# A change to a kernel

A Trainium2 kernel in raw Bass. Each change is traced through the code before it is run; then its result is given, and at the end why.

## The inputs

From the reference program:

~~~python
D_MODEL = 1024
BATCH = 1
SEQ = 512
DEPTH = 1
DEC_BATCH = 8
DEC_SEQ = 8
PAST_LEN = 4096
PAGE_SIZE = 128
EPS = 1e-6
D_FF = ((8 * D_MODEL // 3 + 127) // 128) * 128
GLA_WIDTH = D_MODEL // 2
GLA_HEADS = 4
GLA_DV = GLA_WIDTH // GLA_HEADS
GLA_DK = GLA_DV // 2
GLA_QK_WIDTH = GLA_HEADS * GLA_DK
GLA_GATE_RANK = 16
GLA_TAU = 16.0
GLA_CHUNK = 16
S5_WIDTH = D_MODEL - GLA_WIDTH
S5_P = 16
S5_GROUPS = S5_WIDTH // S5_P
S5_N = 64
S5_DT_MIN = 0.001
S5_DT_MAX = 0.1
MIX_WIDTH = GLA_WIDTH + S5_WIDTH
CROSS_HEADS = 4
CROSS_DH = D_MODEL // CROSS_HEADS
MEM_LEN = 256
IN_SIZES = (GLA_QK_WIDTH, GLA_QK_WIDTH, GLA_WIDTH, GLA_GATE_RANK, GLA_WIDTH, S5_WIDTH)
IN_WIDTH = sum(IN_SIZES)
SPLIT_POINTS = tuple(int(s) for s in np.cumsum(IN_SIZES)[:-1])
kernel_name = "hymba_gla_s5_macaron_decode_step"
~~~

The reference program's inputs, by name, type and shape:

~~~text
x_prompt: float32 [1, 512, 1024]
x_sample: float32 [8, 8, 1024]
state_gla: float32 [1, 8, 4, 64, 128]
state_s5_re: float32 [1, 8, 32, 64]
state_s5_im: float32 [1, 8, 32, 64]
cache_mem_k: float32 [1, 8, 256, 4, 256]
cache_mem_v: float32 [1, 8, 256, 4, 256]
mem_prompt: float32 [1, 256, 1024]
g_ffn1: float32 [1, 1024]
w_ffn1_gu: float32 [1, 1024, 5632]
w_ffn1_down: float32 [1, 2816, 1024]
g_mix: float32 [1, 1024]
w_in: float32 [1, 1024, 2064]
w_gla_gate: float32 [1, 16, 256]
b_gla_gate: float32 [1, 256]
g_gla_out: float32 [1, 128]
s5_lambda_re: float32 [1, 32, 64]
s5_lambda_im: float32 [1, 32, 64]
s5_log_dt: float32 [1, 32]
s5_b_re: float32 [1, 32, 64, 16]
s5_b_im: float32 [1, 32, 64, 16]
s5_c_re: float32 [1, 32, 16, 64]
s5_c_im: float32 [1, 32, 16, 64]
s5_d: float32 [1, 32, 16]
s5_w_glu: float32 [1, 32, 16, 16]
s5_b_glu: float32 [1, 32, 16]
w_out: float32 [1, 1024, 1024]
g_cross: float32 [1, 1024]
g_mem: float32 [1, 1024]
w_cq: float32 [1, 1024, 1024]
w_ckv: float32 [1, 1024, 2048]
w_co: float32 [1, 1024, 1024]
g_ffn2: float32 [1, 1024]
w_ffn2_gu: float32 [1, 1024, 5632]
w_ffn2_down: float32 [1, 2816, 1024]
g_final: float32 [1024]
~~~

## The kernel

This version passes the check below. Parts that the changes do not touch are left out, as marked.

~~~python
import math
from contextlib import ExitStack
import concourse.bass as bass
from concourse import mybir
F32 = mybir.dt.float32
F32R = mybir.dt.float32r
I32 = mybir.dt.int32
ALU = mybir.AluOpType
ACT = mybir.ActivationFunctionType
AX = mybir.AxisListType.X
P = 128
D = 1024
KD = D // P
TP, NB, BT = 512, 8, 8
TS = NB * BT
T = TP + TS
# ... lines 17 to 42 left out
def hymba_kernel(nc, A, O, consts):
    with ExitStack() as ctx:
# ... lines 45 to 50 left out
        def S(name):
            if name not in sems:
                sems[name] = ctx.enter_context(nc.semaphore(name))
            return sems[name]
# ... lines 55 to 77 left out
        gs, us, act = (gua[:, i, :] for i in range(3))
# ... lines 79 to 93 left out
        PS = ctx.enter_context(nc.psum_tensor("PS", [P, 8, 512], F32))
        def bank(b, *dims, at=0, rows=P):
            n = 1
            for d in dims:
                n *= d
            v = PS[0:rows, :, :].rearrange("p b n -> p (b n)")[:, b * 512 + at:b * 512 + at + n]
            if len(dims) == 1:
                return v
            names = "abcd"[:len(dims)]
            return v.rearrange(f"p ({' '.join(names)}) -> p {' '.join(names)}",
                               **{k: d for k, d in zip(names[1:], dims[1:])})
# ... lines 105 to 162 left out
        sig, sog = (view(MM, 1280, T), us), (gs, act)
# ... lines 164 to 197 left out
        A11, A12, S1, S2, S4, A22, S3 = range(7)
# ... lines 199 to 241 left out
        FIRST_UNIT = [0]
# ... lines 243 to 270 left out
        ss, rt, r_ready = S("ss"), S("rt"), S("r_ready")
# ... lines 272 to 293 left out
        def _(e):
# ... lines 295 to 325 left out
            def load(n):
                g, i = blocks[n]
                K, col = g["K"], g["at"][i]
                if n >= 4 and n - 4 in sevens:
                    v = units.index((n - 4) // 2 * 2)
                    e.wait_ge(S("sum_ok"), 4 * v + 4)
# ... lines 332 to 411 left out
        def _(e):
# ... lines 413 to 417 left out
            def sums(m):
                if m > 1:
                    e.wait_ge(acc_ready, 8 * (m - 1))
                e.wait_ge(ss, m)
# ... lines 422 to 429 left out
            TTT, TSC = e.tensor_tensor, e.tensor_scalar
# ... lines 431 to 605 left out
        def _(e):
# ... lines 607 to 629 left out
            def dense_group(gi, xa, xb, ready=None, in_first=None, **kw):
                g = groups[gi]
                first = 0
                if ready or in_first:
                    first = 2
                    dense(g["n0"], 0, g["K"], xa, xb, ready=ready, inside=in_first and (in_first, KD - 3), **kw)
                    dense(g["n0"] + 1, 1, g["K"], xa, xb, **kw)
                for i in range(first, g["n"]):
# ... lines 638 to 641 left out
            def rms(m):
# ... lines 643 to 646 left out
                mean_squares(acc, mean_d, 4).then_inc(ss, 1)
            def spread_roots():
# ... lines 649 to 652 left out
                last.then_inc(ss, 1)
# ... lines 654 to 710 left out
            def unit(v):
                n, first, U = units[v], v in FIRST_UNIT, u_bank(v)
# ... lines 713 to 717 left out
                if first:
# ... lines 719 to 723 left out
                if first:
# ... lines 725 to 728 left out
                product(v, S1, 2, tok_h[:, :, 0, :], tok_l[:, :, 0, :])
# ... lines 730 to 732 left out
                product(v, S2, U, tok_h[:, :, 2, :], tok_l[:, :, 2, :], begins=False)
                e.wait_ge(S("e_ok"), 4 * v + 2)
                product(v, S4, 2, xh[:, hi, hi_t], xl[:, hi, hi_t], begins=False)
# ... lines 736 to 739 left out
                product(v, S3, U, tok_h[:, :, 1, :], tok_l[:, :, 1, :], begins=False)
            def seven_group(i, within=None, each=None):
# ... lines 742 to 744 left out
                for b in range(KD):
# ... lines 746 to 751 left out
                    if within and b == 3:
                        within()
# ... lines 754 to 763 left out
            seven_group(1, within=s5_turn)
# ... lines 765 to 1198 left out
                return last
            def turn_last(i):
                if i == 0:
                    e.wait_ge(ss, 4)
                    e.wait_ge(r_ready, 4)
                turn_out(0, i, i + 1)
                turn_out(1, i, i + 1)
                if i == 2:
                    e.wait_ge(ps_free, seq(len(blocks)) + 1)
                if i >= 2:
                    turn_out(2, i - 2, i - 1)
            n0 = groups[FFN2]["n0"]
            dense(n0, 0, KD, xh, xl, ready=(x_lo, 24), inside=(lambda: rms(3), KD - 3))
            dense(n0 + 1, 1, KD, xh, xl)
            seven_group(2)
            seven_group(3)
            seven_group(4, each=turn_last)
            e.wait_ge(acc_ready, 8 * 3 + KD - 1)
            for j in range(NT):
                mm(bank(1, 1, at=j), acc[:, j * P:(j + 1) * P], mean_d[:, 0:1], start=j == 0, stop=False, skip_group_check=True)
            for j in (0, 1):
                turn_out(j, KD - 2, KD - 1)
            e.wait_ge(sq_ready, 8 * 3 + KD)
            for j in range(NT):
                w = min(P, T - j * P)
                last = mm(bank(1, 1, at=j, rows=w), sq[:, 1, j * P:j * P + w], mean_d[:, 0:1], start=False, stop=True, skip_group_check=True)
            last.then_inc(ss, 1)
            e.wait_ge(ps_free, seq(len(blocks)) + 2)
            turn_out(3, 0, KD - 1)
            for j in (0, 1, 3):
                turn_out(j, KD - 1, KD).then_inc(S("y_tr"), 1)
            e.wait_ge(S("yst_ok"), 1)
            turn_out(2, KD // 2, KD).then_inc(S("y_tr"), 1)
            e.wait_ge(S("yo_d"), 1)
            turn_out(4, 0, KD).then_inc(S("y_tr"), 1)
        @block.scalar
        def _(e):
            mark = Mark(e)
            def conv(n):
                if n >= len(blocks) or n in sevens:
                    return
                K = blocks[n][0]["K"]
                e.wait_ge(raw_in[n % 4], 16 * (n // 4 + 1))
                e.wait_ge(mm_done, seq(n) + 1)
                e.activation(wh[:, n % 2, 0:K * P], raw[:, n % 4, 0:K * P], ACT.Copy).then_inc(w_hi, 1)
            def group(gi, body, hook=None):
                g = groups[gi]
                for i in range(g["n"]):
                    n = g["n0"] + i
                    if hook and i == 0 and gi:
                        hook()
                    if n != 1:
                        conv(n + 2)
                    if n == 0:
                        hook()
                        conv(3)
                    body(i // 2, n, i % 2)
            def norm_in(m, i, par):
                k = i * 2 + par
                if 8 * (m - 1) + k > 1:
                    e.wait_ge(acc_ready, 8 * (m - 1) + k - 1)
                if m == 1 and k == 0:
                    e.wait_ge(S("prep_in"), 10)
                if m < 4:
                    e.activation(chunk(xh, k), chunk(h, k), ACT.Copy,
                                 scale=gains[:, gain_of[m], bass.ds(k, 1)]).then_inc(x_hi, 1)
                e.activation(sq[:, par, :], chunk(h, k), ACT.Square).then_inc(sq_ready, 1)
                if m == 4 and k < KD - 1:
# ... lines 1267 to 1275 stand in the diff
                e.wait_ge(raw_in[units[v] % 4], 16 * (units[v] // 4 + 1))
                if v >= 2:
                    e.wait_ge(S("pr_done"), 7 * v - 11)
# ... lines 1279 to 1291 stand in the diff
                    e.wait_ge(mm_done, seq(n) + 2)
                e.activation(operand(v, S3, 0), sum3, ACT.Copy).then_inc(S("hi_ok"), 1)
                e.wait_ge(raw_in[n % 4], 16 * (n // 4 + 1))
                e.activation(operand(v, A22, 0), raw[:, n % 4, 512:1024].rearrange("p (k n) -> p k n", k=HK),
                             ACT.Copy).then_inc(S("hi_ok"), 1)
            def gained(k, which):
                e.activation(xg[:, k, :], h[:, k, :], ACT.Copy, scale=gains[:, which, k:k + 1]).then_inc(S("xg_ok"), 1)
            def tokens_high(k, base=0):
                kk = k % HK
                if k < HK:
                    e.wait_ge(S("t_sum"), base + kk + 1)
                    e.activation(tok_h[:, kk, 0, :], tok_f[:, kk, 0, :], ACT.Copy).then_inc(S("t_hi"), 1)
                else:
                    e.wait_ge(S("t_sum"), base + HK + 3 * kk + 3)
                    e.activation(tok_h[:, kk, 1:4, :], tok_f[:, kk, 1:4, :], ACT.Copy).then_inc(S("t_hi"), 1)
            def keep(v, done, out, b, **kw):
                e.wait_ge(S("pr_done"), 7 * v + done)
                e.activation(out, bank(b, TH), ACT.Copy, **kw).then_inc(S("e_ok"), 1)
            def unit(v):
                high_last(v)
                if v:
                    e.wait_ge(S("c_ok"), 2 * v - 1)
                keep(v, 1, e1, u_bank(v))
                high_gate(after(v)) if after(v) else conv(units[v] + 2)
                if v:
                    e.wait_ge(S("c_ok"), 2 * v)
                keep(v, 2, e5, 2, scale=-1.0)
                high_sums(after(v)) if after(v) else conv(units[v] + 3)
                keep(v, 4, e2, u_bank(v))
                if v not in FIRST_UNIT:
                    hidden_high(v - 1)
                keep(v, 6, e4, 3)
                e.wait_ge(g_scaled, before(v) + 1)
                e.wait_ge(hid, before(v))
                e.activation(act[:], gs[:], ACT.Silu).then_inc(g_act, 1)
            def hidden_high(v):
                e.wait_ge(hid, before(v) + 1)
                e.activation(yh[:, tile_of(v), :], us[:], ACT.Copy).then_inc(hid_hi, 1)
            def hidden(i, n, par, g):
                if par == 0:
                    e.wait_ge(g_scaled, i + (g["f0"] + 1))
                    e.activation(act[:], gs[:], ACT.Silu).then_inc(g_act, 1)
                else:
                    e.wait_ge(hid, i + (g["f0"] + 1))
                    e.activation(chunk(yh, i), us[:], ACT.Copy).then_inc(hid_hi, 1)
            def second_half_high():
                e.wait_ge(S("kept_ok"), 2)
                for i in range(2):
                    e.activation(xh[:, 2 * i:2 * i + 2, TH:T], kept[i], ACT.Copy).then_inc(S("kept_ok"), 1)
            def seven_group(i):
                for v in range(FIRST_UNIT[i], FIRST_UNIT[i + 1]):
                    unit(v)
                hidden_high(v)
                g = groups[groups.index(seven_groups[i]) + 1]
                for b in range(KD):
                    n = g["n0"] + b
                    if b < KD - 2 or i in (1, 4):
                        conv(n + 2)
                    if i in (0, 2, 3):
                        if b == KD - 3:
                            high_gate(v + 1)
                        elif b == KD - 2:
                            high_sums(v + 1)
                    if i == 1 and b == 2:
                        second_half_high()
                    if i == 4:
                        if b == KD - 1:
                            mark(e.activation(mst[:, 5:6], eps[:], ACT.Sqrt), "act_own")
                        e.wait_ge(ps_free, seq(n) + 3)
# ... lines 1361 to 1664 left out
            e.wait_ge(ss, 5)
# ... lines 1666 to 1671 left out
            e.activation(yo[0:TS, 4, D // 2:D], bank(YB[4] + 1, D // 2, rows=TS), ACT.Copy, scale=yst[0:TS, 0, 4:5]).then_inc(S("yo_a"), 1)
            e.wait_ge(S("yo_a"), 2)
            e.dma_start(O["y_p"][0, 3 * P:4 * P, :], yo[:, 3, :]).then_inc(y_out, 16)
            e.wait_ge(S("yo_a"), 3)
            e.wait_ge(S("yo_d"), 3)
            e.dma_start(O["y_s"].rearrange("b t d -> (b t) d"), yo[0:TS, 4, :]).then_inc(y_out, 16)
            e.wait_ge(s5_out, 16 * 6)
            e.wait_ge(gla_out, 64)
        @block.vector
        def _(e):
            mark = Mark(e)
            TTT, TSC, STT, CP = e.tensor_tensor, e.tensor_scalar, e.scalar_tensor_tensor, e.tensor_copy
            def own(ins):
                mark(ins, "dve_own")
            def point(ins, value):
                ins.then_inc(S("dve_points"), 1)
                e.wait_ge(S("dve_points"), value)
            def conv(n):
                if n >= len(blocks) or n in sevens:
                    return
                K = blocks[n][0]["K"]
                e.wait_ge(w_hi, seq(n) + 1)
                TTT(wl[:, n % 2, 0:K * P], raw[:, n % 4, 0:K * P], wh[:, n % 2, 0:K * P].bitcast(F32), ALU.subtract).then_inc(w_lo, 1)
            def group(gi, body, hook=None, after=None):
                g = groups[gi]
                for i in range(g["n"]):
                    n = g["n0"] + i
                    if hook and i == 0:
                        if not gi:
                            conv(2)
                        hook()
                        if gi:
                            conv(n + 2)
                    e.wait_ge(mm_done, seq(n) + 3)
                    body(i // 2, n, i % 2)
                    if n == 0:
                        conv(3)
                    elif not (hook and i == 0) and n != 1:
                        conv(n + 2)
                    if after:
                        after(i // 2, n, i % 2)
            def halves(b):
                return PS[:, b:b + 2, 0:TH]
            def two(ap):
                return ap.rearrange("p (a t) -> p a t", a=2)
            def norm_in(m, i, par):
                k = i * 2 + par
                if m < 4:
                    e.wait_ge(x_hi, i * 2 + (8 * m + par + 1))
                    STT(chunk(xl, k), chunk(h, k), gains[:, gain_of[m], bass.ds(k, 1)], chunk(xh, k).bitcast(F32),
                        ALU.mult, ALU.subtract).then_inc(x_lo, 1)
            def inverse(root, square, tmp, name):
                own(e.reciprocal(root, root))
                newton(root, square, tmp, name)
            def newton(root, square, tmp, name):
                own(STT(tmp, root, -0.5, root, ALU.mult, ALU.mult))
                own(STT(tmp, square, EPS, tmp, ALU.add, ALU.mult))
                mark(STT(root, tmp, 1.5, root, ALU.add, ALU.mult), name)
            def rms(m):
                if m == 0:
                    e.wait_ge(S("xsq_ok"), NT)
                    own(TSC(row_means, mst[:, 0:NT], 1.0 / D, None, ALU.mult))
                    e.wait_ge(rt, 1)
                    inverse(roots, row_means, row_tmp, "dve_own")
                    for j in range(NT):
                        w = min(P, T - j * P)
                        TSC(xdiag[0:w, j * P:j * P + w], ident[0:w, 0:w], roots[0:w, j:j + 1], float(D), ALU.mult, ALU.mult).then_inc(S("xdiag_ok"), 1)
                    e.wait_ge(ss, 1)
# ... lines 1740 to 1748 stand in the diff
                newton(R[:], us[:] if m == 3 else bank(4, T), gs[:], "r_ready")
            def down(g):
                def body(i, n, par):
                    k = i * 2 + par
                    hk = chunk(h, k)
                    STT(two(hk), halves(2 * par), 0.5 if g["half"] else 1.0, two(hk), ALU.mult, ALU.add).then_inc(ps_free, 1)
                return body
            def normed(g):
                def after(i, n, par):
                    e.wait_ge(ps_free, seq(n) + 3)
                    norm_in(g["norm"], i, par)
                return after if g["norm"] is not None else None
            def down_group(gi, hook=None):
                group(gi, down(groups[gi]), hook=hook, after=normed(groups[gi]))
            def raw_half(n, a):
                return raw[:, n % 4, 512 * a:512 * a + 512]
            def sum_of(j, v):
                g, u = units[v], units[v] + 1
                if j == S1:
                    e.wait_ge(raw_in[g % 4], 16 * (g // 4 + 1))
                    e.wait_ge(raw_in[u % 4], 16 * (u // 4 + 1))
                    if v:
                        e.wait_ge(S("lo_s"), 2 * v - 1)
                    ins = TTT(bank(4, 512), raw_half(u, 0), raw_half(u, 1), ALU.add)
                elif j == S2:
                    e.wait_ge(S("sum_ok"), 4 * v + 1)
                    ins = TTT(bank(5, 512), bank(4, 512), raw_half(g, 0), ALU.add)
                elif j == S3:
                    if v:
                        e.wait_ge(S("lo_s"), 2 * v)
                    ins = TTT(view(MM, 10240, 512), raw_half(g, 0), raw_half(u, 0), ALU.add)
                else:
                    e.wait_ge(S("sum_ok"), 4 * v + 2)
                    ins = TTT(bank(6, 512), bank(5, 512), raw_half(g, 1), ALU.add)
                ins.then_inc(S("sum_ok"), 1)
            def low_sums(v):
                e.wait_ge(S("hi_ok"), 4 * v + 2)
                TTT(operands(v, S1, 3, 1), sums124, operands(v, S1, 3, 0).bitcast(F32), ALU.subtract).then_inc(S("lo_s"), 1)
            def low_last(v):
                e.wait_ge(S("hi_ok"), 4 * v + 3)
                TTT(operand(v, S3, 1), sum3, operand(v, S3, 0).bitcast(F32), ALU.subtract).then_inc(S("lo_s"), 1)
            def tokens_low(k, base=0):
                kk = k % HK
                e.wait_ge(S("t_hi"), base + k + 1)
                if k < HK:
                    TTT(tok_l[:, kk, 0, :], tok_f[:, kk, 0, :], tok_hf[:, kk, 0, :], ALU.subtract).then_inc(S("t1_lo"), 1)
                else:
                    TTT(tok_l[:, kk, 1:4, :], tok_f[:, kk, 1:4, :], tok_hf[:, kk, 1:4, :], ALU.subtract).then_inc(S("t_lo"), 1)
            def token_sums(k, which=G_FFN1):
                kk, gain = k % HK, gains[:, which, k:k + 1]
                if k == HK:
                    mark.n["t_sum"] = HK if which == G_FFN1 else 5 * HK
                if k < HK:
                    e.wait_ge(S("xg_ok"), k + (1 if which == G_FFN1 else HK + 1))
                    TTT(tok_f[:, k, 0, :], xg[:, k, 0:TH], xg[:, k, TH:T], ALU.subtract).then_inc(S("t_sum"), 1)
                else:
                    mark(STT(tok_f[:, kk, 1, :], h[:, k, TH:T], gain, xg[:, kk, TH:T], ALU.mult, ALU.subtract), "t_sum")
                    mark(STT(tok_f[:, kk, 2, :], tok_f[:, kk, 1, :], -1.0, xg[:, kk, 0:TH], ALU.mult, ALU.subtract), "t_sum")
                    STT(tok_f[:, kk, 3, :], h[:, k, 0:TH], gain, tok_f[:, kk, 2, :], ALU.mult, ALU.add).then_inc(S("t_sum"), 1)
                    mark.n["t_sum"] += 1
            def finish(v):
                e.wait_ge(S("pr_done"), 7 * v + 7)
                e.wait_ge(S("e_ok"), 4 * v + 4)
                TTT(two(us[:]), two(sq[:, 1, :]), bank(u_bank(v), TH)[:, None, :].broadcast_to([P, 2, TH]), ALU.subtract).then_inc(S("c_ok"), 1)
                e.wait_ge(S("c_ok"), 2 * v + 2)
                own(TTT(us[:], us[:], R[:], ALU.mult))
                e.wait_ge(g_act, before(v) + 1)
                TTT(us[:], us[:], act[:], ALU.mult).then_inc(hid, 1)
            def hidden_low(v):
                f = tile_of(v)
                e.wait_ge(hid, before(v) + 1)
                e.wait_ge(hid_hi, before(v) + 1)
                TTT(yl[:, f, :], us[:], yh[:, f, :].bitcast(F32), ALU.subtract).then_inc(hid_lo, 1)
# ... lines 1822 to 1832 stand in the diff
                    finish(v - 1)
                low_sums(nxt) if nxt else conv(units[v] + 3)
                if going:
                    hidden_low(v - 1)
                e.wait_ge(S("pr_done"), 7 * v + 5)
                e.wait_ge(S("e_ok"), 4 * v + 3)
                e.wait_ge(g_act, before(v))
                TTT(two(gs[:]), two(sq[:, 0, :]), halves(1), ALU.add).then_inc(S("c_ok"), 1)
                e.wait_ge(S("c_ok"), 2 * v + 1)
                TTT(gs[:], gs[:], R[:], ALU.mult).then_inc(g_scaled, 1)
            def hidden(i, n, par, g):
                if par == 0:
                    TTT(two(gs[:]), halves(6 if n == 2 else 0), two(R[:]), ALU.mult).then_inc(g_scaled, 1)
                    e.wait_ge(g_scaled, i + (g["f0"] + 1))
                    e.sem_inc(ps_free, 1)
                else:
                    TTT(two(us[:]), halves(2), two(R[:]), ALU.mult).then_inc(ps_free, 1)
                    e.wait_ge(ps_free, seq(n) + 3)
                    e.wait_ge(g_act, i + (g["f0"] + 1))
                    TTT(us[:], us[:], act[:], ALU.mult).then_inc(hid, 1)
            def second_half_low():
                e.wait_ge(S("kept_ok"), 4)
                for i in range(2):
                    TTT(xl[:, 2 * i:2 * i + 2, TH:T], kept[i], xh[:, 2 * i:2 * i + 2, TH:T].bitcast(F32), ALU.subtract).then_inc(S("kept_ok"), 1)
            def plain_low(i, n, par, g):
                if par:
                    e.wait_ge(hid, i + (g["f0"] + 1))
                    e.wait_ge(hid_hi, i + (g["f0"] + 1))
                    TTT(chunk(yl, i), us[:], chunk(yh, i).bitcast(F32), ALU.subtract).then_inc(hid_lo, 1)
            def seven_group(i, within=None):
                for v in range(FIRST_UNIT[i], FIRST_UNIT[i + 1]):
                    unit(v)
                finish(v)
                hidden_low(v)
                g = groups[groups.index(seven_groups[i]) + 1]
                for b in range(KD):
                    n = g["n0"] + b
                    e.wait_ge(mm_done, seq(n) + 3)
                    STT(two(h[:, b, :]), halves(2 * (b % 2)), 0.5, two(h[:, b, :]), ALU.mult, ALU.add).then_inc(ps_free, 1)
                    if n == len(blocks) - 1:
                        e.wait_ge(ps_free, seq(n) + 3)
                        TSC(yy[:, b, :], h[:, b, :], gains[:, G_FINAL, b:b + 1], None, ALU.mult).then_inc(S("yy_v"), 1)
                    if b < KD - 2 or i in (1, 4):
# ... lines 1876 to 1882 stand in the diff
                    if i == 1 and b == 2:
# ... lines 1884 to 1889 stand in the diff
                own(TTT(sm[:, 12:14, :], sm[:, 7:9, :], sm[:, 7:9, :], ALU.mult))
                own(TTT(sm[:, 14, :], sm[:, 12, :], sm[:, 13, :], ALU.add))
                mark(e.reciprocal(sm[:, 14, :], sm[:, 14, :]), "prep_in")
                mark(CP(gains[:, 1:, :].rearrange("p i k -> p (i k)"), bank(7, 5 * KD, at=KD)), "prep_in")
            def matrix_step(o):
                out, U, V, p_r, p_i, n = ((WT, Bb, BV, prr, pir, L5), (CA, cU, cV, pr, pi, L5 + 1))[o // 12]
                gg = slice(8 * (o // 3 % 4), 8 * (o // 3 % 4) + 8)
                tv = bank(4, 8, n, P5)
                def over_j(t):
                    return t[:, gg, None, :].broadcast_to([P, 8, n, P5])
                def over_q(t):
                    return t[:, gg, :][:, :, :, None].broadcast_to([P, 8, n, P5])
                if o == 0:
                    e.wait_ge(S("pool_points"), POINT["bb_ok"])
                e.wait_ge(S("s5_mat"), o)
                if o % 3 == 0:
                    ins = TTT(out[:, gg], over_j(U), over_q(p_r), ALU.mult)
                elif o % 3 == 1:
                    ins = TTT(tv, over_j(V), over_q(p_i), ALU.mult)
                else:
                    ins = TTT(out[:, gg], out[:, gg], tv, ALU.add)
# ... lines 1911 to 1923 stand in the diff
                mark(CP(cU[0:64], cc[0:64]), "prep_in")
                mark(TSC(cU[64:128], cc[64:128], -1.0, None, ALU.mult), "prep_in")
                mark(TSC(cV[0:64], cc[64:128], -1.0, None, ALU.mult), "prep_in")
                mark(TSC(cV[64:128], cc[0:64], -1.0, None, ALU.mult), "prep_in")
                e.wait_ge(S("pe_points"), POINT["x0_mm"])
                mark(CP(x0, bank(6, NB, G)), "prep_in")
                mark(CP(x0s, bank(6, NB, G, at=256)), "prep_in")
            e.sem_inc(w_lo, 2)
            e.sem_inc(mm_done, 2)
            e.sem_inc(ps_free, 2)
            e.wait_ge(S("lam_mm"), 1)
            mark(CP(gains[:, G_FFN1, :], bank(1, KD)), "prep_in")
            for k in range(KD):
                xt = bank(2 + 2 * (k % 3), T)
                if k % 2 == 0:
                    e.wait_ge(x_ev[0], k // 2 + 1)
                e.wait_ge(x_hi, k + 1)
                STT(xl[:, k, :], h[:, k, :] if k % 2 == 0 else xt, gains[:, G_FFN1, k:k + 1], xh[:, k, :].bitcast(F32),
                    ALU.mult, ALU.subtract).then_inc(x_lo, 1)
                if k % 2:
                    CP(h[:, k, :], xt).then_inc(x_ev[1], 1)
                if k == 0:
                    conv(0)
                if k == 6:
                    conv(1)
            conv(2)
            rms(0)
            for n in range(8):
                if n == 7:
                    low_sums(0)
                e.wait_ge(mm_done, seq(n) + 3)
                hidden(n // 2, n, n % 2, groups[0])
                if n != 1:
                    conv(n + 3 if n == 0 else n + 2)
                if n == 0:
                    for k in range(HK):
                        token_sums(k)
                elif n == 1:
                    for k in range(HK):
                        tokens_low(k)
                elif n < 6:
                    tokens_low(n + 2)
                plain_low(n // 2, n, n % 2, groups[0])
                if 0 < n < 5:
                    token_sums(n + 3)
# ... lines 1969 to 1975 stand in the diff
            group(4, lambda i, n, par: hidden(i, n, par, groups[4]), after=third_group)
            group(5, down(groups[5]), after=third_down)
            for r in range(1, 8, 2):
                e.wait_ge(S("win_mm"), r + 1)
                mark(CP(Win[:, 4 * r:4 * r + 4, :], bank(5, 4, P)), "s5_v")
            e.wait_ge(S("pe_points"), POINT["kt_mm"])
            e.wait_ge(S("win_a"), 4)
            for q in range(4):
                mark(CP(Kt[:, 8 * q:8 * q + 8, :], PS[32 * q:32 * q + P5, 6:8, :].rearrange("p b (i j) -> p (b i) j", j=P)), "s5_v")
            own(TTT(ktmp, ident[0:P5, None, 0:P5].broadcast_to([P5, G, P5]), dd[:, :, None].broadcast_to([P5, G, P5]), ALU.mult))
            point(TTT(Kt[:, :, 0:P5], Kt[:, :, 0:P5], ktmp, ALU.add), POINT["ktd_ok"])
            e.wait_ge(S("wzg_in"), 16)
            point(TTT(wzg, wzg, gains[:, G_MIX, :][:, :, None].broadcast_to([P, KD, RANK]), ALU.mult), POINT["wzg_ok"])
            def proj(f0, scales):
                def body(i, n, par):
                    f = i * 2 + (f0 + par)
                    TTT(two(chunk(PR, f)), halves(2 * par), two(R[:]), ALU.mult).then_inc(ps_free, 1)
                return body
            def one_col(t, j):
                return t[:, :, j:j + 1].rearrange("p g a -> p (g a)")
            def rotate(r):
                n = min(G, 7 * r + 7) - 7 * r
                gg = slice(7 * r, 7 * r + n)
                e.wait_ge(S("dw_ok"), 2 * r + 2)
                d, dw = bank(4 + r % 4, n, C5), dw_buf[r % 2][:, 0:n * C5P].rearrange("p (g c) -> p g c", g=n)
                p1, p2 = view(Hs, 896 * r, n, C5P), view(Hs, 896 * r + n * C5P, n, C5P)
                own(TTT(p1, d[:, :, 0:C5P], tc[:, gg, :], ALU.mult))
                own(TTT(p2, dw, sg[:, gg, :], ALU.mult))
                own(TTT(zin[:, gg, :], p1, p2, ALU.add))
                mark(TTT(s1[:, :, gg].rearrange("p b g -> p g b"), d[:, :, C5P:C5], s1[:, :, gg].rearrange("p b g -> p g b"), ALU.add), "d_ok")
            def rotate_back(half):
                gg = slice(16 * half, 16 * half + 16)
                own(CP(zin[64:128, gg], zz[0:64, gg]))
                e.wait_ge(S("swap_a"), half + 1)
                own(TTT(zin[:, gg], zin[:, gg], sg[:, gg], ALU.mult))
                own(TTT(zz[:, gg], zz[:, gg], tc[:, gg], ALU.mult))
                mark(TTT(XS[:, gg, 1:C5P], zz[:, gg, 0:C5P - 1], zin[:, gg, 0:C5P - 1], ALU.subtract), "xs_ok")
            q = PR[:, 4:6, :]
            def blocks_of(t, size, TL):
                return t[:, :, 0:TL].rearrange("p a (n s) -> p a n s", s=size)
            def totals(w):
                mark(TTT(TOT[2 * w], TOT[w][:, :, 0:2 * TOT[2 * w].shape[2]:2], TOT[w][:, :, 1:2 * TOT[2 * w].shape[2]:2], ALU.mult), "dve_own")
            def beside(b):
                if b == 3:
                    e.wait_ge(S("cst_in"), 48)
                    e.wait_ge(S("pe_points"), POINT["zg_mm"])
                    point(TTT(two(zg), PS[:, 6:8, 0:TH], two(R[:]), ALU.mult), POINT["zg_ok"])
                elif b == 4:
                    e.wait_ge(S("tt_in"), 16 * L5)
                    for s in range(1, L5, 2):
                        e.wait_ge(S("ut_mm"), s + 1)
                        CP(UT[:, :, s, :], bank(4 + s % 4, G, P5, rows=C5)).then_inc(S("ut_v"), 1)
                elif b == 5:
                    for r in (0, 2, 4):
                        n = min(G, 7 * r + 7) - 7 * r
                        e.wait_ge(S("u2_mm"), r + 1)
                        mark(CP(u2[:, 7 * r:7 * r + n, :], bank(4 + r % 4, n, C5)), "u2_ok")
                elif b == 6:
                    e.wait_ge(S("pool_points"), POINT["tables_ok"])
                    rotate(0)
                    rotate(1)
                elif b == 7:
                    rotate(2)
                    rotate(3)
                elif b == 8:
                    rotate(4)
                    fl = "p g c -> p (g c)"
                    e.wait_ge(S("pool_points"), POINT["keep_ok"])
                    point(e.tensor_tensor_scan(zz.rearrange(fl), keep5.rearrange(fl), zin.rearrange(fl), 0.0, ALU.mult, ALU.add), POINT["scan_ok"])
# ... lines 2045 to 2053 left out
                elif b == 12:
                    e.wait_ge(S("pe_points"), POINT["s1_mm"])
                    own(CP(s1o[:, 0:2, :], bank(6, 2, P)))
                    point(CP(s1o[0:G, 2, :], bank(6, P, at=2 * P, rows=G)), POINT["s1o_ok"])
                    for s in range(1, L5, 2):
                        e.wait_ge(S("zt_mm"), s + 1)
                        mark(CP(zT[:, :, s::L5], bank(5, 4, C5)), "zt_ok")
# ... lines 2061 to 2119 left out
            def chunk_states(f):
                e.wait_ge(S("kv_mm"), f + 1)
                for c in range(NCH):
                    part = PS[:, (1 + 2 * (c % 2), 6 + c % 2)[f], (c // 2) * DV:(c // 2 + 1) * DV]
                    if c == 0:
                        ins = CP(Sall[:, f, 1, :], part)
# ... lines 2126 to 2159 left out
            def gated(i):
# ... lines 2161 to 2166 left out
                if i == 4:
                    for f in range(2):
                        diagonal = QM[:, f, :, :].rearrange("p b t -> p (b t)")
                        last = CP(bass.AP(diagonal.tensor, diagonal.offset, [diagonal.ap[0], [TS + BT, NB], [1, BT]]),
# ... lines 2171 to 2214 left out
            def keep_memory(i, n, par):
                if n == groups[W_Q]["n0"] + 1:
                    for r in range(8):
                        e.wait_ge(S("nat_mm"), r + 1)
                        mark(CP(KVN[:, r // 4, (r % 4) * 512:(r % 4 + 1) * 512], bank(6 + r % 2, 512)), "nat_ok")
# ... lines 2220 to 2231 left out
            def prompt_turned(r):
                e.wait_ge(S("pt_mm"), TURNS["prompt"][r])
                mark(CP(PT[:, :, :, r * P:(r + 1) * P].rearrange("p h j t -> p (h j) t"), bank(2, 8, P)), "pt_ok")
# ... lines 2235 to 2242 left out
            def decode_turned(c):
                e.wait_ge(S("pt_mm"), TURNS["decode"][c])
                e.wait_ge(S("pool_points"), POINT["ptz_zero"])
                for q in range(4):
                    own(CP(PTz[:, :, :, 4 * c + q, BT * q:BT * q + BT], bank(2, 2, H, 4, BT)[:, :, :, q, :]))
                e.sem_inc(S("pt_ok"), 1)
            def keep_keys(b):
                if b >= 2:
                    e.wait_ge(S("ssm_mm"), b - 1)
                for hd in (1, 3):
                    q = 4 * b + hd
                    e.wait_ge(S("kbt_mm"), q + 1)
                    CP(KBT[b % 2][hd].rearrange("p f m -> p (f m)"), bank(4 + q % 3, 512)).then_inc(S("kbt_v"), 1)
            def values_low(f):
                e.wait_ge(S("pv_hi"), f + 1)
                mark(TTT(yl[:, f, 0:TP], bank(4 + f % 2, TP), yh[:, f, 0:TP].bitcast(F32), ALU.subtract), "pv_lo")
            def decode_out(c):
                e.wait_ge(S("pvs_mm"), 4 * (c + 1))
                mark(CP(os[:, c, :], bank(c, M)), "os_ok")
            def decode_low(c):
                e.wait_ge(S("pvs_hi"), c + 1)
                tt = slice(TP + 32 * c, TP + 32 * c + 32)
                mark(TTT(yl[:, :, tt].rearrange("p (h f) t -> p f h t", f=2), bank(2 + c, 2, H, 32),
                         yh[:, :, tt].bitcast(F32).rearrange("p (h f) t -> p f h t", f=2), ALU.subtract), "pvs_lo")
            e.wait_ge(gla_out, 64)
            keep_keys(0)
            prompt_max(0)
            keep_keys(1)
            prompt_probs(0)
            keep_keys(2)
            prompt_max(1)
            prompt_turned(0)
            keep_keys(3)
            prompt_probs(1)
            keep_keys(4)
            decode_max(0)
            prompt_max(2)
            prompt_turned(1)
            keep_keys(5)
            decode_probs(0)
            prompt_probs(2)
            keep_keys(6)
            prompt_max(3)
            prompt_turned(2)
            keep_keys(7)
            decode_turned(0)
            prompt_probs(3)
            decode_max(1)
            prompt_turned(3)
            decode_probs(1)
            decode_out(0)
            values_low(0)
            values_low(1)
            decode_turned(1)
            for f in range(2, 5):
                values_low(f)
            decode_out(1)
            decode_low(0)
            values_low(5)
            values_low(6)
            decode_low(1)
            values_low(7)
            n0 = groups[W_O]["n0"]
            for k in range(KD):
                n = n0 + k
                e.wait_ge(mm_done, seq(n) + 3)
                STT(two(h[:, k, :]), halves(2 * (k % 2)), 1.0, two(h[:, k, :]), ALU.mult, ALU.add).then_inc(ps_free, 1)
                conv(n + 2)
                if k:
# ... lines 2312 to 2317 stand in the diff
            rms(3)
            for b in range(2):
                e.wait_ge(mm_done, seq(n0 + b) + 3)
                hidden(0, n0 + b, b, g)
                if b == 0:
                    low_sums(FIRST_FFN2)
            tokens_low(KD - 1, base=KD)
            plain_low(0, n0 + 1, 1, g)
            for i in range(2, 5):
                seven_group(i)
            e.wait_ge(rt, 5)
            inverse(yst[:, 0, :], bank(1, NT), yst[:, 1, :], "yst_ok")
            for j, at in ((0, 1), (2, 4)):
                e.wait_ge(S("y_tr"), at)
                mark(TSC(yo[:, j, :], bank(YB[j], D), yst[:, 0, j:j + 1], None, ALU.mult), "yo_d")
            e.wait_ge(S("y_tr"), 5)
            mark(TSC(yo[0:TS, 4, 0:D // 2], bank(YB[4], D // 2, rows=TS), yst[0:TS, 0, 4:5], None, ALU.mult), "yo_d")
_INS = ["x_prompt", "x_sample", "state_gla", "state_s5_re", "state_s5_im", "cache_mem_k", "cache_mem_v", "mem_prompt",
        "g_ffn1", "w_ffn1_gu", "w_ffn1_down", "g_mix", "w_in", "w_gla_gate", "b_gla_gate", "g_gla_out", "s5_lambda_re",
        "s5_lambda_im", "s5_log_dt", "s5_b_re", "s5_b_im", "s5_c_re", "s5_c_im", "s5_d", "s5_w_glu", "s5_b_glu", "w_out",
        "g_cross", "g_mem", "w_cq", "w_ckv", "w_co", "g_ffn2", "w_ffn2_gu", "w_ffn2_down", "g_final"]
_OUTS = [("y_p", (1, TP, D)), ("y_s", (NB, BT, D)), ("gla_p", (1, 1, H, DK, DV)), ("s5_re_p", (1, 1, G, N5)),
         ("s5_im_p", (1, 1, G, N5)), ("mem_k", (1, 1, M, H, CD)), ("mem_v", (1, 1, M, H, CD)),
         ("gla_s", (1, NB, H, DK, DV)), ("s5_re_s", (1, NB, G, N5)), ("s5_im_s", (1, NB, G, N5))]
def constants():
    import numpy as np
    c = np.zeros((P, C_END), np.float32)
    c[:, C_ID:C_ID + P] = np.eye(P)
    t = np.arange(T)
    c[:, C_SCAN:C_SCAN + T] = np.where(t < TP, t % CH, t % BT) != 0
    s, u = np.arange(P)[:, None] % CH, np.arange(CH)[None, :]
    levels = [s == u] + [(s // (2 * n) == u // (2 * n)) & (s % (2 * n) < n) & (u % (2 * n) >= n) for n in LEVELS]
    c[:, C_MASK:C_MASK + 7 * CH] = np.concatenate(levels, axis=1)
    c[:, C_CHUNK:C_CHUNK + C5P] = np.arange(C5P) != 0
    c[:, C_BATCH:C_BATCH + NB] = np.arange(P)[:, None] // BT == np.arange(NB)[None, :]
    return c
def kernel(**inputs):
    import numpy as _np
    import concourse.bacc as _bacc
    from concourse import mybir as _mybir
    from concourse.bass_utils import run_bass_kernel_spmd as _run
    nc = _bacc.Bacc("TRN2", target_bir_lowering=False, num_devices=1, dynamic_dma_scratch_size=1024)
    arrays, A, O = {}, {}, {}
    for name in _INS:
        a = _np.ascontiguousarray(inputs[name])
        arrays[f"in_{name}"] = a
        A[name] = nc.dram_tensor(f"in_{name}", a.shape, _mybir.dt.from_np(a.dtype), kind="ExternalInput").ap()
    c = constants()
    arrays["in_constants"] = c
    consts = nc.dram_tensor("in_constants", c.shape, _mybir.dt.float32, kind="ExternalInput").ap()
    for name, shape in _OUTS:
        O[name] = nc.dram_tensor(f"out_{name}", shape, _mybir.dt.float32, kind="ExternalOutput").ap()
    hymba_kernel(nc, A, O, consts)
    r = _run(nc, [arrays], core_ids=[0])
    return tuple(r.results[0][f"out_{name}"] for name, _ in _OUTS)
~~~

## The check

Each version is built for the chip and then run in the instruction-level simulator with its race detector on. The run must end, and the outputs must be finite and agree with the reference within bounds. A version can fail by a data race, a semaphore race, a deadlock, NaN or inf, wrong values, a read of memory that it has not written, or a refusal by the build. The simulator fills memory that was never written with NaN and refuses most reads of bytes that still belong to an earlier tile. The race detector takes semaphore waits and drains, with what follows from them, as order. Queue order serves between TensorE's matmuls and transposes, except in the row-tile case below; on another engine it does not order a compute instruction's write after an earlier compute instruction's read, whatever the distance. It also counts as data races, when nothing orders them, two engines on one PSUM bank and 32-partition quadrant, reads included; two matmuls from different row tiles of one tiling mode into one bank and quadrant; and two Pool instructions in which different Q7 cores both read or both write the same 16 partitions, the cores being counted from each operand's start partition. A wait on an engine's compute instruction covers its earlier compute instructions. Most reads of SBUF or PSUM bytes last written under another tensor's name are refused, padding included.

## Change 1, to the kernel above

~~~diff
--- before.py
+++ after.py
@@ -1267,9 +1267,10 @@
                     e.activation(chunk(yy, k), chunk(h, k), ACT.Copy,
                                  scale=gains[:, G_FINAL, bass.ds(k, 1)]).then_inc(S("yy_ok"), 1)
             def rms(m):
-                e.wait_ge(ss, m + 1)
                 if m == 3:
                     e.wait_ge(S("mean_ok"), 1)
+                else:
+                    e.wait_ge(ss, m + 1)
                 mark(e.activation(R[:], us[:] if m == 3 else bank(4, T), ACT.Ln, bias=eps[:]), "act_own")
                 e.activation(R[:], R[:], ACT.Exp, scale=-0.5).then_inc(rt, 1)
             def high_gate(v):
@@ -1279,13 +1280,13 @@
                 e.activation(operands(v, A11, 2, 0), raw[:, units[v] % 4, :].rearrange("p (s x) -> p s x", s=2),
                              ACT.Copy).then_inc(S("hi_ok"), 1)
             def high_sums(v):
-                e.wait_ge(S("sum_ok"), 4 * v + 4)
+                e.wait_ge(S("sum_ok"), 4 * v + 3)
                 if v >= 2:
                     e.wait_ge(S("pr_done"), 7 * v - 9)
                 e.activation(operands(v, S1, 3, 0), sums124, ACT.Copy).then_inc(S("hi_ok"), 1)
             def high_last(v):
                 n = units[v] + 1
-                e.wait_ge(S("sum_ok"), 4 * v + 3)
+                e.wait_ge(S("sum_ok"), 4 * v + 4)
                 if v:
                     e.wait_ge(S("pr_done"), 7 * v)
                 if v in (0, FIRST_FFN2):
@@ -1740,9 +1741,6 @@
                     mark(CP(R[:], bank(4, T)), "r_ready")
                     return
                 if m == 3:
-                    e.wait_ge(ss, 4)
-                    CP(us[:], bank(4, T)).then_inc(S("mean_ok"), 1)
-                    e.wait_ge(S("mean_ok"), 1)
                     for j in (S1, S2, S3, S4):
                         sum_of(j, FIRST_FFN2)
                 e.wait_ge(rt, m + 1)
@@ -1822,11 +1820,11 @@
             def unit(v):
                 nxt, going = after(v), v not in FIRST_UNIT
                 if nxt:
-                    sum_of(S1, nxt)
+                    for j in (S1, S2, S4):
+                        sum_of(j, nxt)
                 low_last(v)
                 if nxt:
-                    for j in (S2, S3, S4):
-                        sum_of(j, nxt)
+                    sum_of(S3, nxt)
                 else:
                     conv(units[v] + 2)
                 if going:
@@ -1876,7 +1874,7 @@
                         conv(n + 2)
                     if i in (0, 2, 3):
                         if b == KD - 3:
-                            for j in (S1, S2, S3, S4):
+                            for j in (S1, S2, S4, S3):
                                 sum_of(j, v + 1)
                         elif b == KD - 2:
                             low_sums(v + 1)
@@ -1884,6 +1882,9 @@
                         second_half_low()
                     if within and b == 4:
                         within()
+                    elif within and b > 4:
+                        matrix_step(2 * b - 10)
+                        matrix_step(2 * b - 9)
             def parameters_turned():
                 e.wait_ge(S("lam_mm"), 2)
                 mark(CP(sm[:, 7:9, :], bank(4, 2, G)), "prep_in")
@@ -1911,13 +1912,11 @@
                 ins.then_inc(S("s5_mat"), 1)
             def third_group(i, n, par):
                 plain_low(i, n, par, groups[4])
-                first = 2 * i + par + (max(0, i - 2) if not par else max(0, i - 1))
-                matrix_step(first)
-                if not par and i >= 2:
-                    matrix_step(first + 1)
+                matrix_step(6 + 2 * i + par)
             def third_down(i, n, par):
                 normed(groups[5])(i, n, par)
-                matrix_step(16 + 2 * i + par)
+                if 2 * i + par < 6:
+                    matrix_step(18 + 2 * i + par)
             def s5_turned():
                 e.wait_ge(S("pe_points"), POINT["c_mm"])
                 cc = bank(5, G, P5)
@@ -1969,7 +1968,7 @@
                 if n == 3:
                     parameters_turned()
                 elif n == 6:
-                    for j in (S1, S2, S3, S4):
+                    for j in (S1, S2, S4, S3):
                         sum_of(j, 0)
             seven_group(0)
             seven_group(1, within=s5_turned)
@@ -2312,6 +2311,10 @@
                     tokens_low(k - 1, base=KD)
                 e.wait_ge(ps_free, seq(n) + 3)
                 norm_in(3, k // 2, k % 2)
+                if k == KD - 1:
+                    e.wait_ge(ss, 4)
+                    CP(us[:], bank(4, T)).then_inc(S("mean_ok"), 1)
+                    e.wait_ge(S("mean_ok"), 1)
                 token_sums(k, G_FFN2)
             n0 = groups[FFN2]["n0"]
             g = groups[FFN2]
~~~

### Trace

1. The diff, hunk by hunk.
 a. ACT `rms`: for m = 3 only `mean_ok` ≥ 1 is waited, otherwise `ss`.
 b. ACT `high_sums` waits `sum_ok` ≥ 4v+3 instead of 4v+4. `high_last` goes from 4v+3 to 4v+4.
 c. DVE `rms(3)` loses the `ss` wait and the copy of bank 4 into `us`. Its four sums remain.
 d. DVE `unit`: S1, S2, S4 of the next unit, then `low_last(v)`, then S3.
 e. DVE `seven_group`: order S1, S2, S4, S3 at b = 5. Matrix steps 0 to 5 enter at b = 5, 6, 7 of the group with `within`.
 f. `third_group` and `third_down`: new step numbers.
 g. Block 6: order S1, S2, S4, S3.
 h. W_O loop, k = 7: the `ss` wait, the copy into `us` and the `mean_ok` wait stand before `token_sums(7)`.

2. Does hunk a lose the order of ACT after the mean matmuls? `mean_ok` is incremented by `CP(us[:], bank(4, T))`, which DVE issues after `e.wait_ge(ss, 4)`. ACT reads `us` for m = 3, not bank 4. Waiting on that copy therefore carries both facts, and this closes.

3. Can the earlier `ss` ≥ 4 wait of hunk h hang? TensorE's last `ss` increment in `rms(3)` is `inside` the dense block that takes `x_lo` from 24. By k = 7, DVE has issued `conv(n + 2)` and `norm_in(3, 3, 1)`, so `x_lo` and that conversion are not behind the wait. The `sq` of chunk 7 is issued by ACT immediately after its `x_hi` activation inside `norm_in`, with no wait between them. So `token_sums(7)`, now held back, cannot be needed by that Square. Pool's addition into `acc` is left out. On the printed lines there is no cycle.

4. Is bank 4 safe after the copy moved? `CP(us[:], bank(4, T))` covers 576 columns, banks 4 and 5. DVE then waits `mean_ok` ≥ 1, which covers that read, before S1 and S2 write banks 4 and 5. Queue order alone would not serve here, as the Trainium skill's VectorE page says of dependencies without a semaphore. The wait is still there, and it closes the point.

5. The sum order in `unit`. For v = 1, nxt = 2: S1 waits `lo_s` ≥ 3, which is `low_sums(1)`, the DVE reader of banks 4 to 6. `low_sums(1)` itself waited `hi_ok` ≥ 6, the ACT reader. So all three banks are free. S1 raises `sum_ok` to 9, S2 waits 9 and makes 10, S4 waits 10 (4·2+2) and makes 11. `low_last(1)` then makes `lo_s` 4, S3 waits 4 and makes 12. ACT's `high_sums(2)` waits 11, exactly S1, S2, S4. `high_last(2)` waits 12, S3. The general case has the same form.

6. Does holding `low_last(v)` behind S2 and S4 create a cycle? Both read the same raw slots that S1 had already waited for in the old order. S2 and S4 add only `sum_ok` waits satisfied by DVE itself. Units v and v+1 take different slots of the four. `load` takes a slot after the sums of the unit that is four blocks back, not after `low_last(v)`. No cycle.

7. First units. For v = 0, hunk g gives `sum_ok` 1, 2, 3 = S1, S2, S4, and `high_sums(0)` waits 3: right. At b = 5 of seven groups 0, 2 and 3 hunk e gives the same order: right.

8. The remaining entry is `FIRST_FFN2`, whose sums come from DVE `rms(3)`. The retained lines are `for j in (S1, S2, S3, S4):` and `sum_of(j, FIRST_FFN2)`. With F = `FIRST_FFN2`, S1 makes 4F+1 into bank 4, S2 makes 4F+2 into bank 5, S3 makes 4F+3 into `MM` at 10240, and S4 makes 4F+4 into bank 6. ACT's `high_sums(F)` now waits 4F+3. That releases it after S3, with S4 possibly still unissued or in flight. It then copies `sums124`. The three results that this view serves are S1, S2, S4, in banks 4, 5 and 6, since S3 has its own `sum3`. So ACT reads bank 6 while `TTT(bank(6, 512), bank(5, 512), raw_half(g, 1), ALU.add)` may write it. S4 also reads bank 5 while ACT reads it.

9. Is S4 ordered before that read otherwise? The other wait in `high_sums` is `pr_done` ≥ 7F−9, a TensorE event of an earlier unit. Within `high_gate`, the printed waits are raw input and `pr_done`. ACT `rms(3)` waits `mean_ok`, which precedes all four sums. DVE does not wait `rt` until after them. One order could save it: ACT's `hidden` for the first FFN2 block waits `g_scaled`, a DVE instruction after S4. If `high_sums(F)` stood after that Silu, S4 would be covered. The ACT call site is in lines 1361 to 1664, left out. DVE calls `low_sums(FIRST_FFN2)` immediately after block 0's gate scale, which suits a `high_sums` issued during the norm, but that placement is not shown.

10. Matrix steps. The old `third_group` over 12 blocks gave 0 to 15, and the down group 16 to 23. Now b = 5, 6, 7 give (0,1), (2,3), (4,5). `third_group` gives 6 + 0 to 6 + 11 = 17. `third_down` gives 18 to 23 for its first six blocks. Each of 24 steps occurs once and in order, so every `s5_mat` wait is met.

11. The temporary starts at bank 4. `s5_turned` at b = 4 reads banks 5 and 6. Step 0 touches no PSUM. Step 1 waits `s5_mat` ≥ 1, an increment of a later DVE instruction than those reads, which covers them. Step 0 waits `bb_ok`, so Pool's `Bb` is ready. `WT` is now written during the down blocks of seven group 1. Whether its bytes alias something live then, and what Pool's `bb_ok` needs, are left out.

12. Weighing. The sum orders were altered in three places to match `high_sums`, while `rms(3)` kept S3 third. There the lowered count no longer names the write of bank 6. Unless an unseen earlier `g_scaled` wait covers it, the race detector should report DVE's S4 against ACT's read of the same bank and quadrants. The Trainium skill's PSUM page also makes such an overlap a collision. Wrong values in the S4 operand would follow only after that. The forecast is a data race, with the unseen ACT call site and the earlier `WT` writes as the uncertainty.

Verdict before the run: it fails with a data race (chance of passing: 20 in 100).

### Result

The version failed with a data race.

~~~text
PsumBankConflict: PSUM bank conflict (core 0): Activation READ(PS) and the earlier DVE READ(PS) both use PSUM bank 5, partitions 0-31, and nothing orders them: the earlier instruction is DVE instruction #751 and engine Activation is only synchronized with DVE instructions through #750.
Prior Instruction I-15574 : DVE TensorTensor wait:S[sum_ok]>=50 out=[dt.float32@PS_set+3072:[[4096, 128], [1, 512]]] in=[dt.float32@PS_set+2560:[[4096, 128], [1, 512]], dt.float32@raw_set+2560:[[4096, 128], [1, 512]]] op=AluOpType.add  update:S[sum_ok]++1
Current Instruction I-13162 : ACT Activation wait:S[pr_done]>=75 out=[dt.float32r@ARr_set+11264:[[19968, 128], [1024, 3], [1, 512]]] in=[dt.float32@PS_set+2048:[[4096, 128], [1, 1536]], 0, 1, 0] func=ActivationFunctionType.Copy  update:S[hi_ok]++1
~~~

## Trying a fix

Step 8 found it. `sum_ok` ≥ 50 is 4·12+2, so DVE #751 is unit 12's S4, reading bank 5; `pr_done` ≥ 75 is 7·12−9, so ACT's instruction is `high_sums(12)`. `rms(3)` must issue S4 third, as the other three sum sequences do.

~~~diff
--- before.py
+++ after.py
@@ -1742,5 +1742,5 @@
                     return
                 if m == 3:
-                    for j in (S1, S2, S3, S4):
+                    for j in (S1, S2, S4, S3):
                         sum_of(j, FIRST_FFN2)
                 e.wait_ge(rt, m + 1)
~~~

The third increment, 51, now belongs to S4, so ACT's wait for 4·12+3 covers every access to banks 4 to 6. S3 makes 52, which `high_last(12)` awaits. S4 needs only 50, from S2, and S3 needs `lo_s` ≥ 24, from `low_last(11)`, so no cycle appears. What stays open is a later fault that the stop at unit 12 hid, or wrong values from the moved matrix steps; a pass is likely. Chance of passing: 89 in 100.

The patched version passed the check.

The pass confirms that S4 was the open access: with S4 third, the count of 51 stands for S1, S2 and S4. This cures the fault and takes back no part of the change; `high_sums` may still start before S3. The moved copy and matrix steps passed only together with the rest, so neither is proven alone. The patched version was not run on a chip.

## Why change 1 failed

The check counts two engines on one PSUM bank and quadrant as a race, reads included; the Trainium skill's PSUM page has the chip raise a collision error when two such accesses coincide. Before the change, waiting for all four sums covered S4 in any order. A run on a chip could go wrong: that page also measures wrong data in colliding reads, and ACT could also take bank 6 before S4's sum.

The trace in hindsight. Step 8 decided it, naming both the bank 6 write and the shared bank 5 read. Step 9 left open whether an unseen call site of `high_sums` stands after a `g_scaled` wait; "only synchronized with DVE instructions through #750" settles that it has no such cover. Steps 3 and 11 rested on left-out lines: Pool's addition, `WT`'s bytes and `bb_ok`. The patched version keeps those parts, and the check has no objection to them.

To carry over. When a semaphore threshold or the order of the producers that it counts is changed, list every place that issues those producers, entry cases such as `rms(3)` included, and confirm that in each the count, or another wait, covers every access that must come before the consumer. For a consumer in PSUM these include the other engine's reads of the same bank and quadrant.
